# A change to a kernel

A Trainium2 kernel in Tile for eight cores. Each change is traced through the code before it is run; then its result is given, and at the end why.

## The inputs

From the reference program:

~~~python
D_MODEL = 1024
BATCH = 1
SEQ = 1024
DEPTH = 1
CHUNK = 64
HEAD_DIM = 64
D_MIX = D_MODEL
ROPE_THETA = 10000.0
NORM_EPS = 1e-6
SUBLN_EPS = 1e-5
NEG_INF = -1e30
SWA_WIDTH = D_MIX // 2
SWA_HEADS = SWA_WIDTH // HEAD_DIM
SWA_KV_HEADS = 2
SWA_GROUP = SWA_HEADS // SWA_KV_HEADS
SWA_WINDOW = 128
SWA_WINDOW_CHUNKS = SWA_WINDOW // CHUNK
DIFF_WIDTH = D_MIX - SWA_WIDTH
DIFF_HEADS = DIFF_WIDTH // (2 * HEAD_DIM)
Q_BLOCK = 128
Q_A = SWA_HEADS * HEAD_DIM
K_A = SWA_KV_HEADS * HEAD_DIM
V_A = SWA_KV_HEADS * HEAD_DIM
G_A = SWA_WIDTH
Q_B = DIFF_HEADS * 2 * HEAD_DIM
K_B = DIFF_HEADS * 2 * HEAD_DIM
V_B = DIFF_HEADS * 2 * HEAD_DIM
G_B = DIFF_WIDTH
IN_COLS = [Q_A, K_A, V_A, G_A, Q_B, K_B, V_B, G_B]
SPLITS = [int(v) for v in np.cumsum(IN_COLS)[:-1]]
D_IN = int(sum(IN_COLS))
kernel_name = "hymba_swa_sink_diffattn_gated_trunk"
_drawn_inputs = setup_float32
def setup_float32(seed: int = 0) -> dict:
    key = jax.random.key(0)
    ks = jax.random.split(key, 12)
    f32 = jnp.float32
    x = jax.random.normal(ks[0], (BATCH, SEQ, D_MODEL), f32)
    norm_w = 1.0 + 0.02 * jax.random.normal(ks[1], (DEPTH, D_MODEL), f32)
    w_in = jax.random.normal(ks[2], (DEPTH, D_MODEL, D_IN), f32) * D_MODEL ** -0.5
    sinks = 0.5 * jax.random.normal(ks[3], (DEPTH, SWA_HEADS), f32)
    lambda_q1 = 0.1 * jax.random.normal(ks[4], (DEPTH, HEAD_DIM), f32)
    lambda_k1 = 0.1 * jax.random.normal(ks[5], (DEPTH, HEAD_DIM), f32)
    lambda_q2 = 0.1 * jax.random.normal(ks[6], (DEPTH, HEAD_DIM), f32)
    lambda_k2 = 0.1 * jax.random.normal(ks[7], (DEPTH, HEAD_DIM), f32)
    subln_w = 1.0 + 0.02 * jax.random.normal(ks[8], (DEPTH, 2 * HEAD_DIM), f32)
    w_o = jax.random.normal(ks[9], (DEPTH, D_MIX, D_MODEL), f32) * D_MIX ** -0.5
    final_norm_w = 1.0 + 0.02 * jax.random.normal(ks[10], (D_MODEL,), f32)
    return {"x": x, "norm_w": norm_w, "w_in": w_in, "sinks": sinks,
            "lambda_q1": lambda_q1, "lambda_k1": lambda_k1,
            "lambda_q2": lambda_q2, "lambda_k2": lambda_k2,
            "subln_w": subln_w, "w_o": w_o, "final_norm_w": final_norm_w}
def setup_float32(seed=0):
    import zlib
    import numpy as np
    out = dict(_drawn_inputs(seed))
    spreads = {}
    factors = {'norm_w': 3.843,
     'sinks': 64.0,
     'lambda_k1': 5.688,
     'lambda_q2': 6.038,
     'subln_w': 25.096,
     'final_norm_w': 8.493}
    for name, (base, spread) in spreads.items():
        noise = np.random.default_rng([zlib.crc32(name.encode()), seed]).standard_normal(out[name].shape)
        drawn = base * np.exp(spread * noise) if base else spread * noise
        out[name] = __import__('jax').numpy.asarray(drawn.astype(out[name].dtype))
    for name, factor in factors.items():
        out[name] = (out[name] * factor).astype(out[name].dtype)
    return out
def setup_inputs():
    return {k: jnp.asarray(v).astype(jnp.bfloat16) for k, v in setup_float32(0).items()}
~~~

## The kernel

This version passes the check below.

~~~python
import numpy as np
import ml_dtypes
from concourse import mybir
import concourse.bass as bass
from concourse.libnrt import get_dma_mask_from_physical, logical_to_physical_core_id
F32 = mybir.dt.float32
BF = mybir.dt.bfloat16
AF = mybir.ActivationFunctionType
ALU = mybir.AluOpType
AX = mybir.AxisListType
POOL = mybir.EngineType.Pool
G8 = [list(range(8))]
D, S = 1024, 1024
QK, VB, QA, KVA, GG = 0, 512, 768, 1024, 1152
WC = 1664
def input_shard_spec():
    return {"x": (None, ("core_b", "hbm"), None)}
def _rope_table():
    pos = np.arange(S, dtype=np.float32)
    inv = (1.0 / (np.float32(10000.0) ** (np.arange(0, 64, 2, dtype=np.float32) / np.float32(64)))).astype(np.float32)
    f = pos[:, None] * inv[None, :]
    return np.concatenate([np.cos(f), np.sin(f)], axis=1).astype(np.float32)
def _consts():
    eye = np.eye(128, dtype=np.float32)
    mk = np.zeros((128, 128), np.float32)
    mk[:64, 64:] = -1e30
    return np.concatenate([eye, -eye, mk, mk.T], axis=1).astype(ml_dtypes.bfloat16)
def _halo_mask():
    m = np.zeros((8, 2, 128), np.float32)
    m[0, :, 64:] = -1e30
    m[4, :, 64:] = -1e30
    return m.reshape(8, 256).astype(ml_dtypes.bfloat16)
def kernel(tc, ins, outs):
    nc = tc.nc
    x, w, wo, out = ins["x"][0], ins["w_in"][0], ins["w_o"][0], outs[0][0]
    rope_d = nc.inline_tensor(_rope_table(), name="rope_tab")
    const_d = nc.inline_tensor(_consts(), name="const_tab")
    hmask_d = nc.inline_tensor(_halo_mask(), name="hmask_tab")
    with tc.sbuf_pool(name="sb", bufs=1) as sb, tc.sbuf_pool(name="wk", bufs=3) as wk, \
            tc.psum_pool(name="ps", bufs=1) as ps:
        def T(shape, dt, name):
            return sb.tile(shape, dt, name=name)
        BUFS = {"s": 2, "st": 2, "mm": 4}
        def bank(name, shape=None, dt=F32, tag="mm"):
            return ps.tile(shape or [128, 512], dt, name=name, tag=tag, bufs=BUFS[tag])
        qk_r = [T([128, 4, 192], BF, f"qk_r{f}") for f in range(2)]
        v_r = T([128, 4, 2, 130], BF, "v_r")
        kvc = [T([128, 130], BF, f"kvc{f}") for f in range(2)]
        pm = [T([128, 512], BF, f"pm{f}") for f in range(2)]
        ob = [T([128, 4, 128], BF, f"ob{f}") for f in range(2)]
        ev = [T([128, 2, 512], BF, f"ev{i}") for i in range(8)]
        shared = [t[:] for t in qk_r + [v_r, kvc[0]] + pm + ob + ev]
        with tc.collective(replica_groups=G8, shared_outs=shared, sems=16) as cc, tc.manual_schedule():
            sem = list(cc.sems)
            def arms():
                for arm in tc.SwitchCoreId(engines=[POOL], n=128):
                    me, base = arm.logical % 8, arm.logical - arm.logical % 8
                    ph = [logical_to_physical_core_id(base + r, arm.node_id_4) for r in range(8)]
                    def send(r, dst, src, s):
                        cc.remote_dma(dst, src, remote_sem=s, pid=ph[r] % 8, routing_id=arm.pa.rid,
                                      dma_engine_mask=get_dma_mask_from_physical(ph[me], ph[r]))
                    yield me, me % 4, me // 4, send
            ld = nc.sync.dma_start
            xo = [T([128, D], BF, f"xo{f}") for f in range(2)]
            for f in range(2):
                ld(out=xo[f][:], in_=x[f * 128:(f + 1) * 128, :])
            cst = T([128, 512], BF, "cst")
            nw8 = T([8, 128], BF, "nw8")
            nc.scalar.dma_start(out=nw8[:], in_=ins["norm_w"][0].rearrange("(k p) -> k p", p=128))
            nc.scalar.dma_start(out=cst[:], in_=const_d[:, :])
            ident, nident, mqk, mkq = (cst[:, j * 128:(j + 1) * 128] for j in range(4))
            pid = nc.sync.partition_id()
            ra = pid % 4
            cb = pid // 4
            wt = T([128, 8, WC], BF, "wt")
            def wload(dst, n, src, k0, k1):
                return ld(out=wt[:, k0:k1, dst:dst + n], in_=w[k0 * 128:k1 * 128, src].rearrange("(k p) c -> p k c", p=128))
            for k in range(0, 8, 4):
                wload(QK, 256, bass.ds(cb * 256 + 1280, 256), k, k + 4)
                wload(QK + 256, 256, bass.ds(cb * 256 + 1792, 256), k, k + 4)
                if k == 0:
                    rp = T([128, 2, 64], F32, "rp")
                    ld(out=rp[:], in_=rope_d[bass.ds(ra * 256, 256), :].rearrange("(f p) c -> p f c", f=2))
            wload(VB, 256, bass.ds(cb * 256 + 2304, 256), 0, 8)
            wload(QA, 256, bass.ds(cb * 256, 256), 0, 8)
            wload(KVA, 64, bass.ds(cb * 64 + 512, 64), 0, 8)
            wload(KVA + 64, 64, bass.ds(cb * 64 + 640, 64), 0, 8)
            hmask = T([1, 256], BF, "hmask")
            ld(out=hmask[:], in_=hmask_d[bass.ds(pid, 1), :])
            sinks = T([128, 4], BF, "sinks")
            ld(out=sinks[:], in_=ins["sinks"][0:1, bass.ds(cb * 4, 4)].partition_broadcast(128))
            wot = T([128, 8, 1024], BF, "wot")
            subw = T([128, 128], BF, "subw")
            lamt = T([128, 4, 64], BF, "lamt")
            xres = T([128, 2, 512], BF, "xres")
            fnw = T([128, 512], BF, "fnw")
            def late_loads(after):
                g = wload(GG, 256, bass.ds(cb * 256 + 768, 256), 0, 8)
                tc.add_manual_dep(g.ins, after.ins.name, mybir.DependencyInfo(mybir.DependencyClass.Sync, mybir.DependencyReason.DATA), reason="exchange first")
                wload(GG + 256, 256, bass.ds(cb * 256 + 2816, 256), 0, 8)
                ld(out=subw[:], in_=ins["subln_w"][0:1, :].partition_broadcast(128))
                for j, nm in enumerate(["lambda_q1", "lambda_q2", "lambda_k1", "lambda_k2"]):
                    ld(out=lamt[:, j, :], in_=ins[nm][0:1, :].partition_broadcast(128))
                ld(out=wot[:, 0:4, :], in_=wo[0:512, :].rearrange("(k p) c -> p k c", p=128))
                for h in range(2):
                    ld(out=xres[h * 64:(h + 1) * 64, :, :], in_=x.rearrange("(f q) c -> q f c", f=2)[bass.ds(cb * 64, 64), :, h * 512:(h + 1) * 512])
                ld(out=wot[:, 4:8, :], in_=wo[512:1024, :].rearrange("(k p) c -> p k c", p=128))
                for h in range(2):
                    ld(out=fnw[h * 64:(h + 1) * 64, :], in_=ins["final_norm_w"][:].unsqueeze(0)[:, h * 512:(h + 1) * 512].partition_broadcast(64))
            warm = T([128, 512], BF, "warm")
            nc.vector.memset(warm[:], 0.0)
            mhalf = T([128, 4], F32, "mhalf")
            nc.gpsimd.memset(mhalf[:], -0.5)
            ones = T([1, 64], BF, "ones")
            nc.gpsimd.memset(ones[:], 1.0)
            a2v = T([128, 2, 2, 130], BF, "a2v")
            nc.gpsimd.memset(a2v[:, :, :, 128:130], 1.0)
            a2q = [T([128, 4, 192], BF, f"a2q{f}") for f in range(2)]
            kvn = [T([128, 130], BF, f"kvn{f}") for f in range(2)]
            for f in range(2):
                nc.gpsimd.memset(a2q[f][:, :, 64:65], 0.0)
                nc.gpsimd.memset(kvn[f][:, 128:130], 1.0)
            for t in ev:
                nc.gpsimd.memset(t[:].rearrange("p b c -> p (b c)").bitcast(F32), 0.0)
            def rsq(a, n):
                nc.gpsimd.tensor_tensor(out=a, in0=a, in1=mhalf[:, 0:n], op=ALU.pow)
            def warmup(n):
                p = bank("warmp")
                for _ in range(n):
                    nc.tensor.matmul(p[:], lhsT=warm[:, 0:128], rhs=warm[:], start=True, stop=True)
            warmup(7)
            nwp = bank("nwp", [128, 8], BF)
            nc.tensor.transpose(nwp[:], nw8[:], ident[0:8, 0:8])
            nwT = T([128, 8], F32, "nwT")
            nc.vector.tensor_copy(out=nwT[:], in_=nwp[:])
            hT = [T([128, 8, 128], BF, f"hT{f}") for f in range(2)]
            r_o, r2, rt_o = [], [], []
            for f in range(2):
                ss = T([128, 1], F32, f"ss{f}")
                r = T([128, 1], F32, f"r{f}")
                junk = wk.tile([128, D], BF, name="junk")
                nc.scalar.activation(out=junk[:], in_=xo[f][:], func=AF.Square, accum_out=ss[:])
                nc.gpsimd.tensor_scalar(out=r[:], in0=ss[:], scalar1=1.0 / D, scalar2=1e-6, op0=ALU.mult, op1=ALU.add)
                rsq(r[:], 1)
                r_o.append(r)
                tp = bank(f"xT{f}", [128, 8, 128], BF, "s")
                for k in range(8):
                    nc.tensor.transpose(tp[:, k, :], xo[f][:, k * 128:(k + 1) * 128], ident)
                for c in range(2):
                    nc.vector.tensor_tensor(out=hT[f][:, 4 * c:4 * c + 4], in0=tp[:, 4 * c:4 * c + 4, :],
                                            in1=nwT[:, 4 * c:4 * c + 4].unsqueeze(2).to_broadcast([128, 4, 128]), op=ALU.mult)
            warmup(3)
            for f in range(2):
                t = T([128, 96], F32, f"rt{f}")
                nc.vector.tensor_scalar(out=t[:, 0:64], in0=rp[:, f, :], scalar1=r_o[f][:], scalar2=None, op0=ALU.mult)
                nc.vector.tensor_scalar(out=t[:, 64:96], in0=rp[:, f, 32:64], scalar1=r_o[f][:], scalar2=-1.0, op0=ALU.mult, op1=ALU.mult)
                rt_o.append(t)
            def rope(p, nh, t):
                pv = p.rearrange("p (h z d) -> p h z d", h=nh, z=2)
                A = wk.tile([128, 8, 2, 32], F32, name="ropeA")
                B = wk.tile([128, 8, 2, 32], F32, name="ropeB")
                nc.vector.tensor_tensor(out=A[:, 0:nh], in0=pv, in1=t[:, 0:32].unsqueeze(1).unsqueeze(1).to_broadcast([128, nh, 2, 32]), op=ALU.mult)
                for z in range(2):
                    s3 = (t[:, 64:96] if z == 0 else t[:, 32:64]).unsqueeze(1).to_broadcast([128, nh, 32])
                    nc.vector.tensor_tensor(out=B[:, 0:nh, z, :], in0=pv[:, :, 1 - z, :], in1=s3, op=ALU.mult)
                return A[:].rearrange("p h z d -> p h (z d)"), B[:].rearrange("p h z d -> p h (z d)")
            def proj(out_, f, c0, n, ks=range(8)):
                for k in ks:
                    nc.tensor.matmul(out_, lhsT=hT[f][:, k, :], rhs=wt[:, k, c0:c0 + n], start=(k == 0), stop=(k == 7))
            for f in range(2):
                t = T([128, 2], F32, f"r2_{f}")
                nc.gpsimd.tensor_scalar(out=t[:, 0:1], in0=r_o[f][:], scalar1=0.5, scalar2=None, op0=ALU.mult)
                nc.gpsimd.tensor_scalar(out=t[:, 1:2], in0=r_o[f][:], scalar1=0.4, scalar2=None, op0=ALU.mult)
                r2.append(t)
            m2 = T([128, 128], F32, "m2")
            for c in range(2):
                nc.gpsimd.tensor_tensor(out=m2[:, c * 64:(c + 1) * 64], in0=ident[:, 0:64], in1=ident[:, 64:128], op=ALU.add)
            pqk = [bank(f"pqk{f}", tag="st") for f in range(2)]
            for ks in (range(0, 4), range(4, 8)):
                for f in range(2):
                    proj(pqk[f][:], f, QK, 512, ks)
            pv_ = [bank(f"pv{f}", [128, 256]) for f in range(2)]
            for f in range(2):
                proj(pv_[f][:], f, VB, 256)
            qf = [T([128, 4, 64], F32, f"qf{f}") for f in range(2)]
            for f in range(2):
                A, B = rope(pqk[f][:], 8, rt_o[f])
                qh, ql, kh = (a2q[f][:, :, c:c + 64] for c in (0, 64, 128))
                nc.vector.tensor_tensor(out=qf[f][:], in0=A[:, 0:4], in1=B[:, 0:4], op=ALU.add)
                nc.gpsimd.tensor_tensor(out=kh, in0=A[:, 4:8], in1=B[:, 4:8], op=ALU.add)
                nc.scalar.copy(out=qh, in_=qf[f][:])
                last = (nc.gpsimd if f == 0 else nc.vector).tensor_tensor(out=ql[:, :, 1:64], in0=qf[f][:, :, 1:64], in1=qh[:, :, 1:64], op=ALU.subtract)
                for me, a, b, send in arms():
                    for j in range(4):
                        send(4 * b + j, qk_r[f][:, a, :], a2q[f][:, j, :], sem[f])
                cc.wait_inc(sem[f], 64, acquire=[qk_r[f][:]])
                if f == 0:
                    for g in range(2):
                        nc.scalar.activation(out=a2v[:, :, g, 0:128], in_=pv_[g][:].rearrange("p (h d) -> p h d", h=2), func=AF.Copy, scale=r_o[g][:])
            for me, a, b, send in arms():
                for j in range(4):
                    send(4 * b + j, v_r[:, a, :, :], a2v[:, j // 2, :, :], sem[2])
            cc.wait_inc(sem[2], 64, acquire=[v_r[:]])
            late_loads(last)
            sk32 = T([128, 4], F32, "sk32")
            sk8 = T([128, 4], F32, "sk8")
            nc.gpsimd.tensor_copy(out=sk32[:], in_=sinks[:])
            nc.gpsimd.tensor_scalar(out=sk8[:], in0=sinks[:], scalar1=8.0, scalar2=None, op0=ALU.mult)
            qa = [T([128, 4, 64], BF, f"qa{f}") for f in range(2)]
            def swa_proj(f):
                pq = bank(f"pqa{f}", [128, 384])
                proj(pq[:], f, QA, 384)
                A, B = rope(pq[:, 0:320], 5, rt_o[f])
                nc.gpsimd.tensor_tensor(out=kvn[f][:, 0:64], in0=A[:, 4], in1=B[:, 4], op=ALU.add)
                nc.scalar.activation(out=kvn[f][:, 64:128], in_=pq[:, 320:384], func=AF.Copy, scale=r_o[f][:])
                if f == 1:
                    for me, a, b, send in arms():
                        send(4 * b + (a + 1) % 4, kvc[0][64:128, :], kvn[1][64:128, :], sem[3])
                    cc.wait_inc(sem[3], 16, acquire=[kvc[0][64:128, :]])
                else:
                    nc.gpsimd.tensor_copy(out=kvc[1][64:128, :], in_=kvn[0][64:128, :])
                nc.gpsimd.tensor_copy(out=kvc[f][0:64, :], in_=kvn[f][0:64, :])
                nc.gpsimd.tensor_tensor(out=qa[f][:], in0=A[:, 0:4], in1=B[:, 0:4], op=ALU.add)
            qkaT = [T([128, 4, 128], BF, f"qkaT{f}") for f in range(2)]
            def swa_tr(f):
                tq = bank(f"tqa{f}", [128, 4, 128], BF)
                for j in range(2):
                    nc.tensor.transpose(tq[:, j, :], qa[f][:, 2 * j:2 * j + 2, :].rearrange("p z d -> p (z d)"), ident)
                for j, t in enumerate((kvc[f], kvn[f])):
                    for z in range(2):
                        nc.tensor.transpose(tq[z * 64:(z + 1) * 64, 2 + j, :], t[:, 0:64], ident)
                nc.scalar.copy(out=qkaT[f][:], in_=tq[:])
            sw = {}
            def swa_scores(f):
                qkT = qkaT[f]
                m4 = T([128, 4], F32, f"m4{f}")
                nb = T([128, 4], F32, f"nb{f}")
                es = T([128, 4], F32, f"es{f}")
                pa = T([128, 4, 128], BF, f"pa{f}")
                sz = [bank(f"sa{f}{z}", [128, 2, 128]) for z in range(2)]
                if f == 0:
                    for z in range(2):
                        nc.tensor.matmul(sz[z][0:64].rearrange("p a b -> p (a b)"), lhsT=ones[:], rhs=hmask[:], start=True, stop=False)
                for c in range(2):
                    for j in range(2):
                        for z in range(2):
                            pr = slice(z * 64, z * 64 + 64)
                            masked = f == 0 and c == 0
                            nc.tensor.matmul(sz[z][c * 64:(c + 1) * 64, j, :], lhsT=qkT[pr, j, c * 64:(c + 1) * 64],
                                             rhs=qkT[pr, 2 + c, :], start=not masked, stop=(not masked or j == 1))
                for z in range(2):
                    nc.vector.reduce_max(out=m4[:].rearrange("p (j z) -> p z j", z=2)[:, z], in_=sz[z][:], axis=AX.X)
                nc.vector.tensor_tensor(out=m4[:], in0=m4[:], in1=sk8[:], op=ALU.max)
                nc.vector.tensor_scalar(out=nb[:], in0=m4[:], scalar1=-0.125, scalar2=None, op0=ALU.mult)
                nc.gpsimd.tensor_tensor(out=es[:], in0=sk32[:], in1=nb[:], op=ALU.add)
                for h in range(4):
                    nc.scalar.activation(out=pa[:, h, :], in_=sz[h % 2][:, h // 2, :], func=AF.Exp, scale=0.125, bias=nb[:, h:h + 1])
                nc.scalar.activation(out=es[:], in_=es[:], func=AF.Exp)
                sw[f] = (pa, es)
            us = [T([128, 512], F32, f"u{f}") for f in range(2)]
            pmo = [T([128, 512], BF, f"pmo{f}") for f in range(2)]
            def gates(f):
                pg = bank(f"pg{f}")
                proj(pg[:], f, GG, 512)
                th = wk.tile([128, 512], F32, name="th")
                nc.scalar.activation(out=th[:], in_=pg[:], func=AF.Tanh, scale=r2[f][:, 0:1])
                nc.vector.scalar_tensor_tensor(out=us[f][:], in0=th[:], scalar=1.0, in1=pg[:], op0=ALU.add, op1=ALU.mult)
                ub = us[f][:, 256:512]
                nc.gpsimd.tensor_scalar(out=ub, in0=ub, scalar1=r2[f][:, 1:2], scalar2=None, op0=ALU.mult)
                nc.gpsimd.tensor_tensor(out=pmo[f][:, 256:512].rearrange("p (h d) -> p h d", h=2), in0=ub.rearrange("p (h d) -> p h d", h=2),
                                        in1=subw[:].unsqueeze(1).to_broadcast([128, 2, 128]), op=ALU.mult)
            oas = {}
            def swa_out1(f):
                pa, es = sw[f]
                tp = bank(f"tpa{f}", [128, 4, 128], BF)
                for h in range(4):
                    nc.tensor.transpose(tp[:, h, :], pa[:, h, :], ident)
                paT = T([128, 4, 128], BF, f"paT{f}")
                nc.scalar.copy(out=paT[:], in_=tp[:])
                oas[f] = paT
            def swa_out2(f):
                pa, es = sw[f]
                paT = oas[f]
                oa = bank(f"oa{f}", [128, 4, 65])
                for h in range(4):
                    for c in range(2):
                        nc.tensor.matmul(oa[c * 64:(c + 1) * 64, h, :], lhsT=paT[:, h, c * 64:(c + 1) * 64],
                                         rhs=(kvc, kvn)[c][f][:, 64:129], start=True, stop=True)
                rs = wk.tile([128, 4], F32, name="rs")
                nc.vector.tensor_tensor(out=rs[:], in0=oa[:, :, 64], in1=es[:], op=ALU.add)
                nc.vector.reciprocal(out=rs[:], in_=rs[:])
                nc.vector.tensor_scalar(out=rs[:], in0=rs[:], scalar1=r2[f][:, 0:1], scalar2=None, op0=ALU.mult)
                uv = us[f][:, 0:256].rearrange("p (h d) -> p h d", h=4)
                nc.gpsimd.tensor_tensor(out=uv, in0=uv, in1=rs[:].unsqueeze(2).to_broadcast([128, 4, 64]), op=ALU.mult)
                nc.vector.tensor_tensor(out=pmo[f][:, 0:256].rearrange("p (h d) -> p h d", h=4), in0=oa[:, :, 0:64], in1=uv, op=ALU.mult)
                for me, a, b, send in arms():
                    for bb in range(2):
                        send(a + 4 * bb, pm[f][b * 64:(b + 1) * 64, :], pmo[f][bb * 64:(bb + 1) * 64, :], sem[4 + f])
                cc.wait_inc(sem[4 + f], 24, acquire=[pm[f][:]])
            nlam = T([128, 1], F32, "nlam")
            def lam():
                lp = T([128, 2, 64], F32, "lp")
                nc.gpsimd.tensor_tensor(out=lp[:], in0=lamt[:, 0:2, :], in1=lamt[:, 2:4, :], op=ALU.mult)
                ls = T([128, 2], F32, "ls")
                nc.vector.reduce_sum(out=ls[:], in_=lp[:], axis=AX.X)
                nc.scalar.activation(out=ls[:], in_=ls[:], func=AF.Exp)
                nc.gpsimd.tensor_tensor(out=nlam[:], in0=ls[:, 1:2], in1=ls[:, 0:1], op=ALU.subtract)
                nc.gpsimd.tensor_scalar(out=nlam[:], in0=nlam[:], scalar1=-0.2, scalar2=None, op0=ALU.add)
            qT = [T([128, 4, 128], BF, f"qT{f}") for f in range(2)]
            kT = T([128, 4, 2, 128], BF, "kT")
            def qkt(f):
                tq = bank(f"tq{f}", [128, 4, 128], BF)
                tk = bank(f"tk{f}", [128, 4, 128], BF)
                for i in range(4):
                    nc.tensor.transpose(tq[:, i, :], qk_r[f][:, i, 0:128], ident)
                for i in range(4):
                    for z in range(2):
                        nc.tensor.transpose(tk[z * 64:(z + 1) * 64, i, :], qk_r[f][:, i, 128:192], ident)
                nc.vector.tensor_copy(out=qT[f][:], in_=tq[:])
                nc.scalar.copy(out=kT[:, :, f, :], in_=tk[:])
                nc.vector.memset(kT[64:65, :, f, :], 1.0)
            kTf = kT[:].rearrange("p a f b -> p (a f b)")
            st_ = {}
            def stA(i):
                mx2 = wk.tile([128, 2], F32, name="mx2")
                n = (i + 1) * 128
                for c in range(0, n, 512):
                    e = min(n, c + 512)
                    s_ = bank("sc", tag="s")
                    nc.tensor.matmul(s_[:, 0:e - c], lhsT=qT[i % 2][:, i // 2, :], rhs=kTf[:, c:e], start=True, stop=(e != n))
                    if e == n:
                        nc.tensor.matmul(s_[:, n - 128 - c:n - c], lhsT=mkq, rhs=ident, start=False, stop=True)
                    nc.vector.reduce_max(out=mx2[:, c // 512:c // 512 + 1], in_=s_[:, 0:e - c], axis=AX.X)
                mx = wk.tile([128, 1], BF, name="mx")
                if n > 512:
                    nc.vector.tensor_tensor(out=mx[:], in0=mx2[:, 0:1], in1=mx2[:, 1:2], op=ALU.max)
                else:
                    nc.vector.tensor_copy(out=mx[:], in_=mx2[:, 0:1])
                st_[i] = mx
            def stM(i):
                mx = st_[i]
                mrow = bank("mrow", [128, 128])
                nc.tensor.matmul(mrow[:], lhsT=mx[:].to_broadcast([128, 128]), rhs=nident, start=True, stop=True)
                nc.vector.tensor_copy(out=qT[i % 2][64:65, i // 2, :], in_=mrow[64:65, :])
            def stB(i):
                pt = wk.tile([128, 8, 128], BF, name="pt")
                for c in range(0, i + 1, 4):
                    m = min(4, i + 1 - c)
                    st = bank("st", tag="st")
                    for j in range(c, c + m):
                        o = st[:, (j - c) * 128:(j - c + 1) * 128]
                        nc.tensor.matmul(o, lhsT=kT[:, j // 2, j % 2, :], rhs=qT[i % 2][:, i // 2, :], start=True, stop=(j != i))
                        if j == i:
                            nc.tensor.matmul(o, lhsT=mqk, rhs=ident, start=False, stop=True)
                    nc.scalar.activation(out=pt[:, c:c + m, :].rearrange("p a b -> p (a b)"), in_=st[:, 0:m * 128], func=AF.Exp, scale=0.125)
                st_[i] = pt
            def stC(i):
                pt = st_[i]
                ov = bank("ov", [128, 130])
                for j in range(i + 1):
                    nc.tensor.matmul(ov[:, 0:129], lhsT=pt[:, j, :], rhs=v_r[:, j // 2, j % 2, 0:129], start=(j == 0), stop=(j == i))
                rc = wk.tile([128, 1], F32, name="rc")
                oo = T([128, 128], BF, f"oo{i}")
                nc.vector.reciprocal(out=rc[:], in_=ov[:, 128:129])
                nc.vector.tensor_scalar(out=oo[:], in0=ov[:, 0:128], scalar1=rc[:], scalar2=None, op0=ALU.mult)
                f = i % 2
                for me, a, b, send in arms():
                    for bb in range(2):
                        send(i // 2 + 4 * bb, ob[f][b * 64:(b + 1) * 64, a, :], oo[bb * 64:(bb + 1) * 64, :], sem[6 + f])
            def o_recv(f):
                cc.wait_inc(sem[6 + f], 4 * 16 + 4 * 8, acquire=[ob[f][:]])
            y_, mT_ = {}, {}
            def ymm(f, js, last):
                y, mT = y_[f], mT_[f]
                for j in js:
                    for b in range(2):
                        for h in range(2):
                            nc.tensor.matmul(y[h * 64:(h + 1) * 64, :], lhsT=mT[:, j, b * 64:(b + 1) * 64],
                                             rhs=wot[:, (j // 2) * 4 + b * 2 + j % 2, h * 512:(h + 1) * 512],
                                             start=False, stop=(last and j == js[-1] and b == 1))
            def fin1a(f):
                tm = bank(f"tma{f}", [128, 2, 128], BF)
                mT = mT_[f] = T([128, 4, 128], BF, f"mT{f}")
                for j in range(2):
                    nc.tensor.transpose(tm[:, j, :], pm[f][:, j * 128:(j + 1) * 128], ident)
                nc.scalar.copy(out=mT[:, 0:2, :], in_=tm[:])
            def fin1b(f):
                y = y_[f] = bank(f"y{f}")
                nc.tensor.matmul(y[:], lhsT=ident, rhs=xres[:, f, :], start=True, stop=False)
                ymm(f, [0, 1], False)
            dd = {}
            def fin2a(f):
                obv = ob[f][:].rearrange("p (h t) d -> p h t d", t=2)
                df = T([128, 2, 128], F32, f"df{f}")
                s2 = T([128, 2], F32, f"s2{f}")
                nc.vector.scalar_tensor_tensor(out=df[:], in0=obv[:, :, 1, :], scalar=nlam[:], in1=obv[:, :, 0, :], op0=ALU.mult, op1=ALU.add)
                for h in range(2):
                    junk = wk.tile([128, 128], BF, name="junk4")
                    nc.scalar.activation(out=junk[:], in_=df[:, h, :], func=AF.Square, accum_out=s2[:, h:h + 1])
                nc.gpsimd.tensor_scalar(out=s2[:], in0=s2[:], scalar1=1.0 / 128, scalar2=1e-5, op0=ALU.mult, op1=ALU.add)
                rsq(s2[:], 2)
                dd[f] = df, s2
            def fin2b(f):
                df, s2 = dd[f]
                mb = T([128, 2, 128], BF, f"mb{f}")
                for h in range(2):
                    nc.vector.scalar_tensor_tensor(out=mb[:, h, :], in0=df[:, h, :], scalar=s2[:, h:h + 1],
                                                   in1=pm[f][:, 256 + h * 128:384 + h * 128], op0=ALU.mult, op1=ALU.mult)
                tm = bank(f"tmb{f}", [128, 2, 128], BF)
                for j in range(2):
                    nc.tensor.transpose(tm[:, j, :], mb[:, j, :], ident)
                nc.scalar.copy(out=mT_[f][:, 2:4, :], in_=tm[:])
            def fin2c(f):
                ymm(f, [2, 3], True)
                fs = T([128, 1], F32, f"fs{f}")
                junk = wk.tile([128, 512], BF, name="junk5")
                nc.scalar.activation(out=junk[:], in_=y_[f][:], func=AF.Square, accum_out=fs[:])
                dd[f] = fs
            def fin2d(f):
                fp = bank(f"fp{f}", [128, 1])
                nc.tensor.matmul(fp[:], lhsT=m2[:], rhs=dd[f][:], start=True, stop=True)
                fr = T([128, 1], F32, f"fr{f}")
                nc.vector.tensor_scalar(out=fr[:], in0=fp[:], scalar1=1.0 / D, scalar2=1e-6, op0=ALU.mult, op1=ALU.add)
                rsq(fr[:], 1)
                dd[f] = fr
            def fin2e(f):
                yo = T([128, 512], BF, f"yo{f}")
                nc.vector.scalar_tensor_tensor(out=yo[:], in0=y_[f][:], scalar=dd[f][:], in1=fnw[:], op0=ALU.mult, op1=ALU.mult)
                order = [0, 2, 4, 6] if f == 0 else [7, 5, 3, 1]
                for me, a, b, send in arms():
                    for aa in range(4):
                        if a == aa:
                            send(0, ev[2 * a + f][:, b, :], yo[:], sem[8 + 2 * a + f])
                    if me == 0:
                        for i in order:
                            cc.wait_inc(sem[8 + i], 24, acquire=[ev[i][:]])
                for i in order:
                    for h in range(2):
                        ld(out=out[i * 128:(i + 1) * 128, h * 512:(h + 1) * 512].rearrange("(b p) c -> p b c", b=2), in_=ev[i][h * 64:(h + 1) * 64])
            swa_proj(1)
            swa_proj(0)
            qkt(0)
            qkt(1)
            steps = {
                0: [lambda: swa_tr(0), lambda: swa_tr(1)],
                1: [lambda: swa_scores(0), lam],
                2: [lambda: gates(0), lambda: swa_out1(0)],
                3: [lambda: swa_out2(0), lambda: swa_scores(1)],
                4: [lambda: gates(1), lambda: swa_out1(1)],
                5: [lambda: swa_out2(1), lambda: fin1a(0)],
                6: [lambda: fin1b(0), lambda: fin2a(0)],
                7: [lambda: fin2b(0), lambda: fin2c(0)],
                8: [lambda: fin2d(0), lambda: fin1a(1)],
                9: [lambda: fin2e(0), lambda: fin1b(1)],
            }
            seq = [0, 2, 4, 6, 7, 5, 3, 1]
            for n in range(10):
                if n < 8:
                    stA(seq[n])
                if n >= 2:
                    stC(seq[n - 2])
                if 0 <= n - 1 < 8:
                    stM(seq[n - 1])
                for g in steps[n][:1]:
                    g()
                if 0 <= n - 1 < 8:
                    stB(seq[n - 1])
                for g in steps[n][1:]:
                    g()
                if n == 5:
                    o_recv(0)
            o_recv(1)
            fin2a(1)
            fin2b(1)
            fin2c(1)
            fin2d(1)
            fin2e(1)
~~~

## The check

Each version is built for the chip and then run in the instruction-level simulator with its race detector on. The run must end, and the outputs must be finite and agree with the reference within bounds. A version can fail by a data race, a semaphore race, a deadlock, NaN or inf, wrong values, a read of memory that it has not written, or a refusal by the build. The simulator fills memory that was never written with NaN and refuses most reads of bytes that still belong to an earlier tile. Tile gives a tile its slot at its first write; tiles of one tag take their slots in the order in which the code first writes them, while other ready work may be reordered; a deadlock over slots is found when the kernel is built.

## Change 1, to the kernel above

~~~diff
--- before.py
+++ after.py
@@ -50,15 +50,19 @@
         ob = [T([128, 4, 128], BF, f"ob{f}") for f in range(2)]
         ev = [T([128, 2, 512], BF, f"ev{i}") for i in range(8)]
         shared = [t[:] for t in qk_r + [v_r, kvc[0]] + pm + ob + ev]
-        with tc.collective(replica_groups=G8, shared_outs=shared, sems=16) as cc, tc.manual_schedule():
+        with tc.collective(replica_groups=G8, shared_outs=shared, sems=17) as cc, tc.manual_schedule():
             sem = list(cc.sems)
+            sent, cur = [0] * 128, [0]
             def arms():
                 for arm in tc.SwitchCoreId(engines=[POOL], n=128):
                     me, base = arm.logical % 8, arm.logical - arm.logical % 8
                     ph = [logical_to_physical_core_id(base + r, arm.node_id_4) for r in range(8)]
                     def send(r, dst, src, s):
-                        cc.remote_dma(dst, src, remote_sem=s, pid=ph[r] % 8, routing_id=arm.pa.rid,
-                                      dma_engine_mask=get_dma_mask_from_physical(ph[me], ph[r]))
+                        mask = get_dma_mask_from_physical(ph[me], ph[r])
+                        cc.remote_dma(dst, src, remote_sem=s, local_sem=sem[16], pid=ph[r] % 8, routing_id=arm.pa.rid,
+                                      dma_engine_mask=mask)
+                        sent[arm.logical] += bin(mask).count("1")
+                    cur[0] = arm.logical
                     yield me, me % 4, me // 4, send
             ld = nc.sync.dma_start
             xo = [T([128, D], BF, f"xo{f}") for f in range(2)]
@@ -423,14 +427,17 @@
                 nc.vector.tensor_scalar(out=fr[:], in0=fp[:], scalar1=1.0 / D, scalar2=1e-6, op0=ALU.mult, op1=ALU.add)
                 rsq(fr[:], 1)
                 dd[f] = fr
+            yos = [T([128, 512], BF, f"yo{f}") for f in range(2)]
             def fin2e(f):
-                yo = T([128, 512], BF, f"yo{f}")
+                yo = yos[f]
                 nc.vector.scalar_tensor_tensor(out=yo[:], in0=y_[f][:], scalar=dd[f][:], in1=fnw[:], op0=ALU.mult, op1=ALU.mult)
                 order = [0, 2, 4, 6] if f == 0 else [7, 5, 3, 1]
                 for me, a, b, send in arms():
                     for aa in range(4):
                         if a == aa:
                             send(0, ev[2 * a + f][:, b, :], yo[:], sem[8 + 2 * a + f])
+                    if f == 1:
+                        cc.wait_inc(sem[16], sent[cur[0]], acquire_for_writing=[t[:] for t in a2q + [a2v, kvn[1]] + pmo + yos], block_collective=True)
                     if me == 0:
                         for i in order:
                             cc.wait_inc(sem[8 + i], 24, acquire=[ev[i][:]])
~~~

### Trace

1. The diff, hunk by hunk.
 - `sems=16` becomes `sems=17`, so `sem[16]` is a new semaphore. `sent` (128 counters) and `cur` are Python lists.
 - `send` keeps its destination, source and remote semaphore, adds `local_sem=sem[16]`, and adds the popcount of `mask` to `sent[arm.logical]`. Each arm sets `cur[0]` before its yield.
 - The two `yo{f}` tiles, [128, 512] BF, are created in `yos` before `fin2e`, and `yo = yos[f]` replaces the local `T(...)`.
 - In `fin2e(1)` each arm gains one wait on `sem[16]` for `sent[cur[0]]`, with `acquire_for_writing` over `a2q`, `a2v`, `kvn[1]`, `pmo` and `yos`, and `block_collective=True`.

2. Semaphore numbering. Old indices in use are 0 and 1 (qk), 2 (v), 3 (kv halo), 4 and 5 (`pm`), 6 and 7 (`ob`), and 8 to 15 (`ev`, from `sem[8 + 2 * a + f]` with a up to 3). Does 16 overlap any of them? The highest remote index is 8 + 6 + 1 = 15, so 16 is used only as the local semaphore. The Trainium skill gives 256 hardware semaphores per core, of which some are reserved, so one more is small.

3. Is the popcount the right unit for one send? The old waits tell how many increments a transfer delivers. `sem[0]` takes four sends inside one group of four and waits for 64, so 16 each. `sem[4 + f]` takes one send from the own group and one from the other, and waits for 24 = 16 + 8. `o_recv` writes it out as `4 * 16 + 4 * 8`. A cross-group transfer therefore counts 8, an in-group one 16. The Trainium skill's DMA page says a semaphore counts the participating engines, each posting +1 after its data. An engine mask with 16 or 8 bits set gives those numbers, and the new code takes them from the same mask object that it passes. That the local side counts in the same unit is not printed; the remote constants are consistent with it.

4. Running the counter by hand for core 0 (a = 0, b = 0). qk f = 0: four sends to 0..3, 64. qk f = 1: 128. v: 192. The halo in `swa_proj(1)`: one send to core 1, 208. `swa_out2(0)`: cores 0 and 4, 16 + 8, 232. `swa_out2(1)`: 256. `stC` for eight values of i, 24 each: 448. `fin2e(0)`: one send to core 0, 464. `fin2e(1)`: 480 before the wait is written. For core 5 (a = 1, b = 1) everything up to `stC` is also 448, because each pair of sends has one in-group and one cross-group target; the two `fin2e` sends go to core 0 across groups at 8 each, giving 464.

5. Is the count complete when Python evaluates `sent[cur[0]]`? `fin2e(1)` is the last call in the file, and in its arm loop the send stands above the wait. Every earlier `arms()` loop ran over all its arms during tracing. So the constant is the total of all sends of that arm's core, with none left to come. `cur[0] = arm.logical` is set just before the yield, and the body for that arm runs before the generator resumes, so an arm cannot take its neighbour's number. The closure `send` also reads `arm.logical` while that arm is current.

6. Could a partial set of increments meet the wait? The threshold equals the sum of all increments to `sem[16]` on that core, so 480 on core 0 needs every engine of every send. The DMA page warns of two transfers in flight sharing a semaphore, where a wait for a part of the sum passes early on the later transfer's completions. Here there is a single wait and it asks for the whole sum, so there is no intermediate threshold to fool. Other cores use `sem[16]` only as their own local semaphore, so no remote write reaches it.

7. Does the wait form a cycle? It stands on the Pool queue after the final send of the same arm. The sends it awaits are all earlier in Pool program order. On core 0 the `ev` waits now come after it, but core 0's own sends do not depend on those waits, and the peers' sends to `ev` do not wait for anything that core 0's Pool does after this wait. After it Pool has no work that another core needs: the stores of `ev` follow on the sync queue. The receiver need not act for a transfer to land.

8. Hoisting `yos`. Are two tiles created before use a slot problem? Their names `yo0` and `yo1` stay distinct, each in pool `sb` with `bufs=1`, and a slot comes at the first write. `yo0` is written in `fin2e(0)`, `yo1` in `fin2e(1)`, both before the list in the wait names them. Space is the same two 1 KiB rows.

9. The acquire list. `a2q`, `a2v`, `kvn[1]`, `pmo` and `yos` are all written long before. It leaves out the eight `oo{i}` tiles sent in `stC`. Can that expose their bytes? Each `oo{i}` has its own name and slot, is written once, and nothing writes it afterwards. Its sends also count on `sem[16]`, so they have finished when the wait passes. Late release of the listed tiles costs nothing, since no other tile shares their names.

10. End of the collective. An increment still in flight while a semaphore is cleared would be a semaphore race. The single wait needs all 480 or 464 increments, and `block_collective=True` names the collective as what it holds. Every arm, not only `me == 0`, writes this wait.

11. Weighing. No step found an access or increment without an order, values are untouched, and operands of compute instructions are the same. The riskiest addition is the wait for `sent[cur[0]]`: too large a total would hang, and it is closed by `sent[arm.logical] += bin(mask).count("1")` matching the 16 and 8 of the remote waits. The rest of the uncertainty is how the builder treats the local semaphore. The forecast is that the version passes.

Verdict before the run: it passes the check (chance of passing: 73 in 100).

### Result

The version passed the check.

## Why change 1 passed

A near version deadlocked:

~~~text
concourse.bass_interp.DeadlockException: Deadlock detected!
 Core 0 deadlocked waiting for Sem97 (barrier_Pool_Activation_PE_DVE_SP_release), sem=0 is_ge 1 in instruction I-9394
 Core 0 deadlocked waiting for Sem97 (barrier_Pool_Activation_PE_DVE_SP_release), sem=0 is_ge 1 in instruction I-9396
~~~

From that version to this one:

~~~diff
--- before.py
+++ after.py
@@ -53,5 +53,5 @@
         with tc.collective(replica_groups=G8, shared_outs=shared, sems=17) as cc, tc.manual_schedule():
             sem = list(cc.sems)
-            sent = [0] * 8
+            sent, cur = [0] * 128, [0]
             def arms():
                 for arm in tc.SwitchCoreId(engines=[POOL], n=128):
@@ -62,5 +62,6 @@
                         cc.remote_dma(dst, src, remote_sem=s, local_sem=sem[16], pid=ph[r] % 8, routing_id=arm.pa.rid,
                                       dma_engine_mask=mask)
-                        sent[me] += bin(mask).count("1")
+                        sent[arm.logical] += bin(mask).count("1")
+                    cur[0] = arm.logical
                     yield me, me % 4, me // 4, send
             ld = nc.sync.dma_start
@@ -437,5 +438,5 @@
                             send(0, ev[2 * a + f][:, b, :], yo[:], sem[8 + 2 * a + f])
                     if f == 1:
-                        cc.wait_inc(sem[16], sent[me], acquire_for_writing=[t[:] for t in a2q + [a2v, kvn[1]] + pmo + yos], block_collective=True)
+                        cc.wait_inc(sem[16], sent[cur[0]], acquire_for_writing=[t[:] for t in a2q + [a2v, kvn[1]] + pmo + yos], block_collective=True)
                     if me == 0:
                         for i in order:
~~~

It could most easily have broken in the number the new Pool wait asks for. `tc.SwitchCoreId(engines=[POOL], n=128)` traces 128 arms, and `me` is `arm.logical % 8`, so sixteen arms share each `me`. A core runs only one of them. `sent[arm.logical]` with `cur[0] = arm.logical` keeps one total per arm: with the 16 and 8 increments that the old waits imply, 480 on core 0 and 464 on core 5. The mask that is counted is the one passed to `cc.remote_dma`.

The near version added into `sent[me]`, so sixteen arms' sends went into one cell. On those figures its first arm for `me == 0` would ask for 16 × 464 + 16 = 7440, while core 0 can raise only 480. `block_collective=True` makes this a real wait on Pool, which never ends. The message names only the barrier Sem97, whose name includes Pool; that Pool hung at `sem[16]` follows from the count, since no other lines differ.

Arms announcing different totals is sound: the join pads the others to the largest. The deciding rule comes from the code, with the tool's behaviour for the wait and the padding.

On a chip. No chip run of this version is shown, and a pass in the simulator leaves that open.

The trace in hindsight. The forecast was right. Step 5 decided it, with steps 4 and 6: the total is kept per arm, is complete when written, and equals every increment. The sums in step 4 recount to 480 and 464. Step 9 is false where it says `yos` "are all written long before": `yo1` is written in the same `fin2e(1)` call, just above its sends; this changes nothing, since its send is counted. Step 7 is loose where it says that the `ev` waits now come after the new wait: only the four of `fin2e(1)` do, and without `block_collective=True` they only declare a count and hold no engine; its conclusion stands. Step 3 rested on a guess, that the local count uses the mask's popcount; the pass settles that the total is reachable in the simulator. The trace did not consider that arms announce different totals, which the join's padding covers.

To carry over. When a count of a core's own sends is summed in Python for a blocking wait on its local semaphore while arms of a core switch are traced, check that its index is unique per arm, since a core runs only one arm and a sum over several cannot be reached.
